# A change to a kernel

A Trainium2 kernel in Tile. Each change is traced through the code before it is run; then its result is given, and at the end why.

## The inputs

From the reference program:

~~~python
D_MODEL = 1024
BATCH = 1
SEQ = 1024
DEPTH = 1
D_INNER = 2 * D_MODEL
D_ATTN = D_INNER // 2
D_SSM = D_INNER - D_ATTN
SB_HEAD_DIM = 64
SB_HEADS = D_ATTN // SB_HEAD_DIM
SSM_HEAD_DIM = 64
SSM_HEADS = D_SSM // SSM_HEAD_DIM
SSM_GROUPS = 2
SSM_STATE = 128
CONV_WIDTH = 4
SSD_CHUNK = 128
Q_BLOCK = 128
NORM_EPS = 1e-6
D_XBC = D_SSM + 2 * SSM_GROUPS * SSM_STATE
D_PROJ = 4 * D_ATTN + D_XBC + SSM_HEADS + D_SSM
DT_MIN = 1e-3
DT_MAX = 1e-1
kernel_name = "hybrid_stickbreak_ssd_layer"
_drawn_inputs = setup_inputs
def setup_inputs(seed: int = 0) -> dict:
    key = jax.random.key(seed)
    ks = jax.random.split(key, 16)
    f = jnp.float32
    nrm = jax.random.normal
    x = nrm(ks[0], (BATCH, SEQ, D_MODEL), f)
    c = nrm(ks[1], (BATCH, D_MODEL), f)
    w_ada = nrm(ks[2], (DEPTH, D_MODEL, 3 * D_MODEL), f) * D_MODEL ** -0.5
    b_ada = 0.02 * nrm(ks[3], (DEPTH, 3 * D_MODEL), f)
    norm_in_gain = 1.0 + 0.1 * nrm(ks[4], (DEPTH, D_MODEL), f)
    w_in = nrm(ks[5], (DEPTH, D_MODEL, D_PROJ), f) * D_MODEL ** -0.5
    conv_w = nrm(ks[6], (DEPTH, CONV_WIDTH, D_XBC), f) * CONV_WIDTH ** -0.5
    conv_b = 0.02 * nrm(ks[7], (DEPTH, D_XBC), f)
    dt0 = jnp.exp(jax.random.uniform(ks[8], (DEPTH, SSM_HEADS), f, math.log(DT_MIN), math.log(DT_MAX)))
    dt_bias = dt0 + jnp.log(-jnp.expm1(-dt0))
    a_log = jnp.log(jax.random.uniform(ks[9], (DEPTH, SSM_HEADS), f, 1.0, 16.0))
    d_skip = 1.0 + 0.1 * nrm(ks[10], (DEPTH, SSM_HEADS), f)
    sb_norm_gain = 1.0 + 0.1 * nrm(ks[11], (DEPTH, D_ATTN), f)
    ssm_norm_gain = 1.0 + 0.1 * nrm(ks[12], (DEPTH, D_SSM), f)
    w_out = nrm(ks[13], (DEPTH, D_INNER, D_MODEL), f) * D_INNER ** -0.5
    norm_f_gain = 1.0 + 0.1 * nrm(ks[14], (D_MODEL,), f)
    return {"x": x, "c": c, "w_ada": w_ada, "b_ada": b_ada, "norm_in_gain": norm_in_gain,
            "w_in": w_in, "conv_w": conv_w, "conv_b": conv_b, "dt_bias": dt_bias,
            "a_log": a_log, "d_skip": d_skip, "sb_norm_gain": sb_norm_gain,
            "ssm_norm_gain": ssm_norm_gain, "w_out": w_out, "norm_f_gain": norm_f_gain}
def setup_inputs(seed=0):
    import zlib
    import numpy as np
    out = dict(_drawn_inputs(seed))
    spreads = {}
    factors = {'conv_b': 7.982, 'd_skip': 4.35}
    for name, (base, spread) in spreads.items():
        noise = np.random.default_rng([zlib.crc32(name.encode()), seed]).standard_normal(out[name].shape)
        drawn = base * np.exp(spread * noise) if base else spread * noise
        out[name] = jnp.asarray(drawn.astype(out[name].dtype))
    for name, factor in factors.items():
        out[name] = (out[name] * factor).astype(out[name].dtype)
    return out
~~~

## The kernel

This version passes the check below. Parts that the changes do not touch are left out, as marked.

~~~python
from contextlib import ExitStack
import concourse.bass as bass
import concourse.tile as tile
from concourse import mybir
from concourse.masks import make_identity
from concourse._compat import with_exitstack
F32 = mybir.dt.float32
F32R = mybir.dt.float32r
AF = mybir.ActivationFunctionType
ALU = mybir.AluOpType
AX = mybir.AxisListType
P = 128
S = 1024
D = 1024
KT = 8
TB = 8
HALF = 512
DP = 6672
EPS = 1e-6
C_Q, C_K, C_V, C_Z, C_XBC, C_DT, C_ZS = 0, 1024, 2048, 3072, 4096, 5632, 5648
@with_exitstack
def hybrid_layer_kernel(
# ... lines 23 to 40 left out
):
    nc = tc.nc
    pinned = [False]
    def K(ins):
        return tc.keep_in_program_order(ins) if pinned[0] else ins
    class Engine:
        def __init__(self, eng):
            self.eng = eng
        def __getattr__(self, name):
            op = getattr(self.eng, name)
            return lambda *args, **kw: K(op(*args, **kw))
    V, A, G, SP = Engine(nc.vector), Engine(nc.scalar), Engine(nc.gpsimd), Engine(nc.sync)
    T = nc.tensor
    cp = ctx.enter_context(tc.tile_pool(name="cp", bufs=1))
    hp = ctx.enter_context(tc.tile_pool(name="hp", bufs=1))
    wp = ctx.enter_context(tc.tile_pool(name="wp", bufs=2))
    sp = ctx.enter_context(tc.tile_pool(name="sp", bufs=2))
    dr = ctx.enter_context(tc.tile_pool(name="dr", bufs=1, space=bass.MemoryType.DRAM))
    pj = ctx.enter_context(tc.tile_pool(name="pj", bufs=2, space=bass.MemoryType.PSUM))
    pz = ctx.enter_context(tc.tile_pool(name="pz", bufs=4, space=bass.MemoryType.PSUM))
    pt = ctx.enter_context(tc.tile_pool(name="pt", bufs=1, space=bass.MemoryType.PSUM))
    pv = ctx.enter_context(tc.tile_pool(name="pv", bufs=1, space=bass.MemoryType.PSUM))
    uid = [0]
    def mk(pool, tag, shape, dtype=F32, bufs=None):
        uid[0] += 1
        kw = {} if bufs is None else {"bufs": bufs}
        return pool.tile(shape, dtype, tag=tag, name=f"{tag}_{uid[0]}", **kw)
    def const(name, shape, dtype=F32):
        return cp.tile(shape, dtype, tag=name, name=name)
    def big(dtype=F32):
        return mk(sp, "big", [P, S], dtype, bufs=8)
    def duo(dtype=F32):
        return mk(sp, "be", [P, 2, S], dtype, bufs=4)
    def bank(pool, tag):
        return mk(pool, tag, [P, HALF])
    rows = mk(sp, "cbm", [P, 2, P], bufs=2)[:, 0, :]
# ... lines 77 to 96 left out
        G.affine_select(out=tri, in_=ones, compare_op=ALU.is_ge, fill=0.0, base=0,
                        pattern=[[1, P]], channel_multiplier=-1)
        tmp4 = mk(sp, "st", [P, 4, P], bufs=2)
        trigt = tmp4[:, 0, :]
        G.affine_select(out=trigt, in_=ones, compare_op=ALU.is_gt, fill=0.0, base=0,
                        pattern=[[-1, P]], channel_multiplier=1)
# ... lines 103 to 124 left out
        cw = const("cw", [P, 60])
# ... lines 126 to 130 left out
    def run(gen):
        for _ in gen:
            pass
    def chain(*gens):
        for g_ in gens:
            yield from g_
    def weave(*parts, until_first=False):
        live = [[g_, tot, 0.0] for g_, tot in parts]
        head = live[0]
        while live if not until_first else head in live:
            it = min(live, key=lambda z: z[2] / z[1])
            try:
                it[2] += next(it[0])
            except StopIteration:
                live.remove(it)
    h_hi, h_lo = [None] * KT, [None] * KT
    def wtile(dtype, tag):
        return mk(wp, tag, [P, 544], dtype, bufs={"raw": 2, "whi": 4, "wlo": 4}[tag])
    def split(raw, n, room=None):
        hi, lo = room or (wtile(F32R, "whi")[:, :n], wtile(F32R, "wlo")[:, :n])
        if pinned[0]:
            V.tensor_copy(hi, raw[:, :n])
        else:
            A.copy(hi, raw[:, :n])
        G.tensor_tensor(lo, raw[:, :n], hi.bitcast(F32), op=ALU.subtract)
        return hi, lo
    def load_f(col, tag="raw"):
        return [load_piece(("f", col, g), tag) for g in range(2)]
    def split_f(halves):
        return [split(raw, HALF) for raw in halves]
    pieces, ready, raws, asked = [], [], [], []
    at = {"split": 0, "wide": 0, "done": 0}
    row = {}
    def load_piece(piece, tag="raw"):
        kind, a, g = piece[0], piece[1], piece[2]
        raw = wtile(F32, tag)
        if kind == "f":
            src = w_in[0][g * HALF:(g + 1) * HALF, a:a + P].rearrange("(k p) f -> p k f", p=P)
            SP.dma_start(raw[:, :HALF].rearrange("p (k f) -> p k f", f=P), src)
        elif kind == "v":
            src = w_in[0][2 * g * P:2 * (g + 1) * P, C_V + a * 256:C_V + (a + 1) * 256]
            SP.dma_start(raw[:, :HALF].rearrange("p (k f) -> p k f", f=256),
                         src.rearrange("(k p) f -> p k f", p=P))
        elif kind == "g":
            SP.dma_start(raw[:, :HALF], w_ada[0][a * P:(a + 1) * P, 2048 + g * HALF:2048 + (g + 1) * HALF])
        elif kind == "b":
            SP.dma_start(raw[0:1, :HALF], b_ada[:, 2048 + g * HALF:2048 + (g + 1) * HALF])
        else:
            src = piece[3][4 * g:4 * g + 4, :, a * P:(a + 1) * P]
            SP.dma_start(raw[:, :HALF].rearrange("p (k t) -> p k t", t=P), src.rearrange("k p t -> p k t"))
        return raw[:, :HALF]
    def load_upto(n):
        while len(raws) < min(len(pieces), n):
            asked.append(clock[0])
            raws.append(load_piece(pieces[len(raws)]))
    def ahead(now=False):
        n = at["split"]
        if n == len(pieces):
            return False
        load_upto(n + 1)
        if clock[0] < asked[n] + 3.5 and not now:
            return False
        kind, a, g = pieces[n][0], pieces[n][1], pieces[n][2]
        raw = raws[n]
        if kind in "gb":
            sl = slice(g * HALF, (g + 1) * HALF)
            if kind == "b":
                gate = row["sum"][0:1, sl]
                V.tensor_tensor(gate, gate, raw[0:1, :], op=ALU.add)
            elif a == 0:
                if g == 0:
                    row["sum"] = mk(sp, "sq", [P, S], bufs=2)
                V.tensor_scalar_mul(row["sum"][:, sl], raw, cact[:, 0:1])
            else:
                V.scalar_tensor_tensor(row["sum"][:, sl], raw, cact[:, a:a + 1], row["sum"][:, sl],
                                       op0=ALU.mult, op1=ALU.add)
        else:
            if at["wide"] - at["done"] == 5:
                return False
            room = [mk(sp, "st", [P, HALF], F32R, bufs=2) for _ in range(2)] if at["wide"] % 5 == 4 else None
            ready.append(split(raw, HALF, room))
            at["wide"] += 1
        at["split"] += 1
        after(2.0, lambda: load_upto(n + 3))
        return True
    def take(n):
        while len(ready) < n:
            assert ahead(True)
        got = ready[:n]
        del ready[:n]
        return got
    def used(n=1):
        at["done"] += n
    def mm_f(ps, wts, k, b):
        ws = slice(k % 4 * P, (k % 4 + 1) * P)
        whi, wlo = wts[k // 4]
        for n, (w, h) in enumerate(((whi, h_hi[k]), (whi, h_lo[k]), (wlo, h_hi[k]))):
            K(T.matmul(ps, w[:, ws], h[:, b * HALF:(b + 1) * HALF],
                       start=(k == 0 and n == 0), stop=(k == KT - 1 and n == 2)))
    def inproj_f(col, evac):
        wts = take(2) if pinned[0] else split_f(load_f(col))
        for b in range(2):
            ps = bank(pj, "pj")
            for k in range(KT):
                mm_f(ps, wts, k, b)
                if pinned[0]:
                    ahead()
                    if b and k % 4 == 3:
                        used()
                yield 0.7
            evac(b, ps)
    def inproj_v(vc, with_dt, v_tiles, dt_raw):
        n = 272 if with_dt else 256
        wts = {}
# ... lines 245 to 250 left out
                raw = wtile(F32, "raw")
# ... lines 252 to 279 left out
    def v_alloc():
        return [mk(sp, "v", [P, S], bufs=3) for _ in range(2)]
# ... lines 282 to 290 left out
    def load_x(i):
        xt[i] = big()
        SP.dma_start(xt[i], x[0, i * P:(i + 1) * P, :])
    def load_ada(k):
        pair = []
        for s in range(2):
# ... lines 297 to 299 left out
            elif n < 8:
                tag = f"h{'hl'[s]}{7 - k}"
                aw = hp.tile([P, 4, 2, P], F32, tag=tag, name=f"aw{n}")
# ... lines 303 to 313 left out
    first = []
# ... lines 315 to 325 left out
    def norm_x(i):
        junk = mk(sp, "om", [P, 1028], bufs=2)
        A.activation(junk[:, :S], xt[i], AF.Square, accum_out=ssq[:, i:i + 1])
        A.activation(rstd[:, i:i + 1], ssq[:, i:i + 1], AF.Sqrt, scale=1.0 / D, bias=eps_t[:, 0:1])
        V.reciprocal(rstd[:, i:i + 1], rstd[:, i:i + 1])
        V.tensor_scalar_mul(xt[i], xt[i], rstd[:, i:i + 1])
# ... lines 332 to 348 left out
    def modulate(k, hb):
        if hb == 0:
            h_hi[k] = hp.tile([P, S], F32R, tag=f"hh{k}", name=f"hh{k}")
            h_lo[k] = hp.tile([P, S], F32R, tag=f"hl{k}", name=f"hl{k}")
        ptt = bank(pt, "pt") if n_mod[0] % 2 else bank(pz, "pz")
# ... lines 354 to 356 left out
        sl = slice(hb * HALF, (hb + 1) * HALF)
        n_mod[0] += 1
        hf = hfs[:, n_mod[0] // 2 % 2, n_mod[0] % 2 * HALF:(n_mod[0] % 2 + 1) * HALF]
        A.activation(hf, ptt, AF.Identity, scale=gsc[:, k:k + 1], bias=shc[:, k:k + 1])
        V.tensor_copy(h_hi[k][:, sl], hf)
        (G if hb else V).tensor_tensor(h_lo[k][:, sl], hf, h_hi[k][:, sl].bitcast(F32), op=ALU.subtract)
    def mm_h(k, hb):
        ws = slice(k * P, (k + 1) * P)
        sl = slice(hb * HALF, (hb + 1) * HALF)
        for n, (w, h) in enumerate(((0, h_hi[k]), (1, h_hi[k]), (0, h_lo[k]))):
            for ps, wt in ((ps_c, first[0]), (ps_b, first[1])):
                K(T.matmul(ps[hb], wt[w][:, ws], h[:, sl],
                         start=(k == 0 and n == 0), stop=(k == KT - 1 and n == 2)))
    WARM = 24
# ... lines 371 to 377 left out
        whi, wlo = mk(sp, "sq", [P, S], F32R, bufs=2), wlos[:, n]
        for g, raw in enumerate(first[n]):
# ... lines 380 to 382 left out
        first[n] = (whi, wlo)
# ... lines 384 to 412 left out
    mm_h(KT - 1, 1)
    tri, trigt, acT, dtb, dcol, cw, aneg = late_consts()
    def conv_in(u, b, ps):
        A.copy(u[:, 3 + b * HALF:3 + (b + 1) * HALF], ps)
    def conv_buf():
        u = mk(sp, "om", [P, 1028], bufs=2)
        G.memset(u[:, 0:3], 0.0)
        return u
    def conv_post(j, u, dst):
        V.tensor_scalar(dst, u[:, 3:3 + S], cw[:, 36 + j:37 + j], cw[:, 48 + j:49 + j],
                        op0=ALU.mult, op1=ALU.add)
        for tap in range(2, -1, -1):
            V.scalar_tensor_tensor(dst, u[:, tap:tap + S], cw[:, 12 * tap + j:12 * tap + j + 1],
                                   dst, op0=ALU.mult, op1=ALU.add)
        th = mk(sp, "th", [P, S], bufs=1)
        A.activation(th, dst, AF.Tanh)
        V.scalar_tensor_tensor(dst, th, 1.0, dst, op0=ALU.add, op1=ALU.mult)
    def conv_tile(j, dst):
        box = []
        def evac(b, ps):
            if b == 0:
                box.append(conv_buf())
            conv_in(box[0], b, ps)
        yield from inproj_f(C_XBC + j * P, evac)
        conv_post(j, box[0], dst)
    u_d = dr.tile([KT, P, S], F32, tag="u_d", name="u_d")
    y_d = dr.tile([KT, P, S], F32, tag="y_d", name="y_d")
    sq_s = mk(sp, "sq", [P, S], bufs=2)
    xs = [None] * 8
    Cg, Bg = [None, None], [None, None]
    Cg[0] = mk(sp, "bc", [P, S], bufs=4)
    Bg[0] = mk(sp, "bc", [P, S], bufs=4)
    for j, ps, dst in ((10, ps_c, Cg[0]), (8, ps_b, Bg[0])):
        u = conv_buf()
        for b in range(2):
            conv_in(u, b, ps[b])
        conv_post(j, u, dst)
    v_cur = v_alloc()
    tmp3 = mk(sp, "st", [P, 4, P], bufs=2)
    dt_raw = tmp3[:, 3, :].rearrange("p (i h) -> p i h", h=16)
    run(inproj_v(0, True, v_cur, dt_raw))
    def xs_tiles(js):
        for j in js:
            xs[j] = big()
            yield from conv_tile(j, xs[j])
    def bc_tiles(g):
        Cg[g] = mk(sp, "bc", [P, S], bufs=4)
        yield from conv_tile(10 + g, Cg[g])
        Bg[g] = mk(sp, "bc", [P, S], bufs=4)
        yield from conv_tile(8 + g, Bg[g])
# ... lines 463 to 469 left out
    V.tensor_tensor(ex, ex, den, op=ALU.mult)
    usq = den
    V.tensor_tensor(usq, ex, ex, op=ALU.mult)
    ser = tmp3[:, 2, :]
    NT = 10
    V.tensor_scalar(ser, usq, 1.0 / (2 * NT + 1), 1.0 / (2 * NT - 1), op0=ALU.mult, op1=ALU.add)
    for n in range(NT - 2, -1, -1):
        V.tensor_tensor(ser, ser, usq, op=ALU.mult)
        V.tensor_scalar_add(ser, ser, 1.0 / (2 * n + 1))
    V.tensor_tensor(ser, ser, ex, op=ALU.mult)
    dt_t = const("dt_t", [P, TB, 16])
    dt_tf = dt_t.rearrange("p i h -> p (i h)")
    V.tensor_scalar(dt_tf, dt_f, 0.0, None, op0=ALU.max)
    V.scalar_tensor_tensor(dt_tf, ser, 2.0, dt_tf, op0=ALU.mult, op1=ALU.add)
    ld = tmp3[:, 1, :].rearrange("p (i h) -> p i h", h=16)
    ldf = ld.rearrange("p i h -> p (i h)")
    V.tensor_tensor(ld, dt_t, aneg.unsqueeze(1).broadcast_to([P, TB, 16]), op=ALU.mult)
    pr = bank(pt, "pt")
    K(T.matmul(pr[:, 0:P], tri, ldf, start=True, stop=True))
    K(T.matmul(pr[:, P:2 * P], trigt, ldf, start=True, stop=True))
    K(T.matmul(pr[:, 2 * P:3 * P], ldf, tri, start=True, stop=True))
    acum = const("acum", [P, TB, 16])
    V.tensor_copy(acum.rearrange("p i h -> p (i h)"), pr[:, 0:P])
    dte = const("dte", [P, TB, 16])
    A.activation(dte.rearrange("p i h -> p (i h)"), pr[:, P:2 * P], AF.Exp)
    V.tensor_copy(acT, pr[:, 2 * P:3 * P])
    acT_d = dr.tile([P, P], F32, tag="acT_d", name="acT_d")
    A.dma_start(acT_d, acT)
    run(xs_tiles(range(0, 4)))
    def ssd_group(g):
        Ct, Bt = Cg[g], Bg[g]
        st = None
        hs = slice(8 * g, 8 * g + 8)
        for ch in range(TB):
            ts_ = slice(ch * P, (ch + 1) * P)
            am = duo().rearrange("p u (h t) -> p u h t", t=P)
            abc, m = am[:, 0], am[:, 1]
            r0 = ch * 16 + 8 * g
            A.dma_start(abc, acT_d[r0:r0 + 8, :].unsqueeze(0).broadcast_to([P, 8, P]))
            for h in range(8):
                V.tensor_scalar(m[:, h, :], abc[:, h, :], acum[:, ch, 8 * g + h:8 * g + h + 1], 0.0,
                                op0=ALU.subtract, op1=ALU.min)
            A.activation(m, m, AF.Exp)
            A.activation(abc, abc, AF.Exp)
            cd = mk(sp, "cdy", [P, 8], bufs=2)
            V.tensor_copy(cd, abc[:, :, P - 1])
            pc = bank(pt, "pt")
            K(T.matmul(pc[:, 0:P], Bt[:, ts_], Ct[:, ts_], start=True, stop=True))
            K(T.transpose(pc[:, P:2 * P], Bt[:, ts_], ident))
            cbm = mk(sp, "cbm", [P, 2, P], bufs=2)
            V.tensor_tensor(cbm[:, 0, :], pc[:, 0:P], tri, op=ALU.mult)
            V.tensor_copy(cbm[:, 1, :], pc[:, P:2 * P])
            V.tensor_tensor(m, m, cbm[:, 0:1, :].broadcast_to([P, 8, P]), op=ALU.mult)
            px = bank(pz, "pz")
            for j in range(4):
                K(T.transpose(px[:, j * P:(j + 1) * P], xs[4 * g + j][:, ts_], ident))
            xd = mk(sp, "sq" if ch % 2 else "v", [P, 2, 8, 64], bufs=2 if ch % 2 else 3)
            V.tensor_tensor(xd[:, 0], px.rearrange("p (h r) -> p h r", r=64),
                            dt_t[:, ch, hs].unsqueeze(2).broadcast_to([P, 8, 64]), op=ALU.mult)
            py = bank(pz, "pz")
            if ch > 0:
                G.tensor_tensor(abc, abc, Ct[:, ts_].unsqueeze(1).broadcast_to([P, 8, P]), op=ALU.mult)
            for j in range(4):
                for e in range(2):
                    h = 2 * j + e
                    po = py[64 * e:64 * e + 64, j * P:(j + 1) * P]
                    K(T.matmul(po, xd[:, 0, h, :], m[:, h, :], start=True, stop=(ch == 0)))
                if ch > 0:
                    for e in range(2):
                        h = 2 * j + e
                        po = py[64 * e:64 * e + 64, j * P:(j + 1) * P]
                        K(T.matmul(po, st[:, h, :], abc[:, h, :], start=False, stop=True))
            for j in range(4):
                jj = 4 * g + j
# ... lines 544 to 559 left out
    def gate_ssm(j):
        box = []
        def evac(b, ps):
            if b == 0:
                box.append(mk(sp, "th", [P, S], bufs=1))
            th, sl = box[0], slice(b * HALF, (b + 1) * HALF)
            A.activation(th[:, sl], ps, AF.Tanh, scale=0.5)
            V.scalar_tensor_tensor(th[:, sl], th[:, sl], 1.0, ps, op0=ALU.add, op1=ALU.mult)
            V.tensor_tensor(xs[j][:, sl], xs[j][:, sl], th[:, sl], op=ALU.mult)
# ... lines 569 to 573 left out
    def gated(j):
        if j == 0:
            A.activation(sq_s, xs[j], AF.Square)
        else:
            sq = mk(sp, "th", [P, S], bufs=1) if pinned[0] else mk(sp, "om", [P, 1028], bufs=2)[:, :S]
            A.activation(sq, xs[j], AF.Square)
            G.tensor_tensor(sq_s, sq_s, sq, op=ALU.add)
        G.tensor_tensor(xs[j], xs[j], cols[:, 100 + j:101 + j].broadcast_to([P, S]), op=ALU.mult)
        if pinned[0]:
            after(6.0, lambda: SP.dma_start(u_d[j], xs[j]))
        else:
            SP.dma_start(u_d[j], xs[j])
    def row_rstd(sq, eps_i, name):
        pr_ = bank(pt, "pt")
        for i in range(TB):
            K(T.matmul(pr_[:, i:i + 1], sq[:, i * P:(i + 1) * P], ones[:, 0:1], start=True, stop=True))
        r = const(name, [P, TB])
        A.activation(r, pr_[:, 0:TB], AF.Sqrt, scale=1.0 / D, bias=eps_t[:, eps_i:eps_i + 1])
        V.reciprocal(r, r)
        return r
# ... lines 594 to 596 left out
    RATE = {"A": 1.1, "V": 0.8}
    def after(delay, fn):
        events.append((clock[0] + delay, fn))
    def pop(q):
        _, fn = late[q].pop(0)
        fn()
    def tick(us):
        clock[0] += us
        for q in "AV":
            credit[q] = credit[q] + us * RATE[q] if late[q] else 0.0
            while late[q] and credit[q] >= 0.0:
                credit[q] -= late[q][0][0]
                pop(q)
        for ev in sorted((e for e in events if e[0] <= clock[0]), key=lambda e: e[0]):
            events.remove(ev)
            ev[1]()
    def flush(q, upto):
        while not upto():
            pop(q)
            credit[q] = min(credit[q], 0.0)
    sq_a_box = []
    def qk(p, box):
        parts = []
        def evac(b, ps):
            if b == 0:
                parts.extend((big(F32R), big(F32R)))
            hi, lo = parts[-2:]
            sl = slice(b * HALF, (b + 1) * HALF)
            A.copy(hi[:, sl], ps)
            V.tensor_tensor(lo[:, sl], ps, hi[:, sl].bitcast(F32), op=ALU.subtract)
        for base in (C_Q, C_K):
            yield from inproj_f(base + p * P, evac)
        box[p] = parts
    zgs = {}
    def zgate_evac(p):
        def evac(b, ps):
            if b == 0:
                zgs[p] = mk(sp, "bc", [P, S], bufs=4)
            zg = zgs[p][:, b * HALF:(b + 1) * HALF]
            A.activation(zg, ps, AF.Sigmoid)
            V.scalar_tensor_tensor(zg, zg, cols[:, 92 + p:93 + p], ps, op0=ALU.mult, op1=ALU.mult)
        return evac
    def zgate(p):
        yield from inproj_f(C_Z + p * P, zgate_evac(p))
    GROUPS = {7: ((7, 0, 512), (7, 512, 512)), 6: ((6, 0, 512), (6, 512, 384)),
              5: ((5, 0, 384), (5, 384, 384)), 4: ((4, 0, 384), (4, 384, 256)),
              3: ((3, 0, 512), (2, 0, 384)), 1: ((1, 0, 256), (0, 0, 128))}
    ROUND = (("v", 2, -1), ("s", 7, 0), ("t", 1, -1), ("t", 0, -1), ("s", 6, 0), ("v", 0, -1), ("s", 5, 0),
             ("t", 7, 0), ("s", 4, 0), ("t", 6, 0), ("v", 6, 0), ("s", 3, 0), ("t", 5, 0), ("t", 4, 0),
             ("v", 4, 0), ("s", 1, 0), ("t", 3, 0), ("t", 2, 0))
    tiles, pav = {}, {}
    seq = {"made": 0, "scanned": [], "weights": set()}
    def scores(p, g):
        qh, ql, kh, kl = box[p]
        flush("A", lambda: not late["A"])
        n_ = seq["made"]
        flush("V", lambda: len(seq["scanned"]) >= n_ - 1)
        seq["made"] += 1
        for i in {i for i, _, _ in GROUPS[g]}:
            if i % 2 == 1:
                tiles[p, i // 2] = [duo(), duo()]
        oms = [mk(sp, "om", [P, 1028], bufs=2), mk(sp, "bc", [P, S], bufs=4)]
        parts = []
        for i, c0, cw_ in GROUPS[g]:
            zs = [bank(pz, "pz") for _ in range(2)]
            mw = max(cw_, 256)
            for n, (a, k_) in enumerate(((qh, kh), (qh, kl), (ql, kh))):
                for e in range(2):
                    r = slice(64 * e, 64 * e + 64)
                    K(T.matmul(zs[e][:, :mw], a[r, i * P:(i + 1) * P], k_[r, c0:c0 + mw],
                               start=(n == 0), stop=(n == 2)))
            parts.append((i, c0, cw_, zs))
        off = {}
        for i, _, _, _ in parts:
            off.setdefault(i, 0 if i == g else 512)
        def sigmoids(i, c0, cw_, z, e):
            W = (i + 1) * P
            last = c0 + cw_ == W
            be, om = tiles[p, i // 2][e][:, i % 2], oms[e][:, off[i] + c0:off[i] + c0 + cw_]
            A.activation(om, z[:, :cw_], AF.Sigmoid, scale=-0.125)
            A.activation(be[:, c0:c0 + cw_ - last], z[:, :cw_ - last], AF.Sigmoid, scale=0.125)
            if last:
                late["V"].append((0.75 + 1.9e-3 * (W - P), lambda: scan(i, e)))
                late["V"].append((0.25 + 0.95e-3 * W, lambda: weights(i, e)))
        def scan(i, e):
            W = (i + 1) * P
            om = oms[e][:, off[i]:off[i] + W]
            diag, rest = om[:, W - P:W][:, ::-1], om[:, 0:W - P][:, ::-1]
            V.tensor_tensor_scan(diag, diag, ident[:, ::-1], 0.0, op0=ALU.mult, op1=ALU.max)
            if i:
                V.tensor_tensor_scan(rest, rest, rest, om[:, W - P:W - P + 1],
                                     op0=ALU.mult, op1=ALU.bypass)
        def weights(i, e):
            W = (i + 1) * P
            be, om = tiles[p, i // 2][e][:, i % 2], oms[e][:, off[i]:off[i] + W]
            V.memset(be[:, W - 1:W], 0.0)
            V.tensor_tensor(be[:, :W - 1], be[:, :W - 1], om[:, 1:W], op=ALU.mult)
            seq["weights"].add((p, i, e))
            if e == 1 and i == parts[-1][0]:
                seq["scanned"].append((p, g))
        for e in range(2):
            for i, c0, cw_, zs in parts:
                cost = 0.3 + 1.6e-3 * cw_
                late["A"].append((cost, lambda i=i, c0=c0, cw_=cw_, z=zs[e], e=e: sigmoids(i, c0, cw_, z, e)))
        tick(1.8)
    bare = [False]
    def turned(p, i):
        for e in range(2):
            if (p, i, e) not in seq["weights"]:
                flush("A", lambda: (p, i, e) in seq["weights"] or not late["A"])
                flush("V", lambda: (p, i, e) in seq["weights"])
            be = tiles[p, i // 2][e][:, i % 2]
            for j0 in range(0, i + 1, 4):
                j1 = min(i + 1, j0 + 4)
                ptt = bank(pj, "pj") if bare[0] and (e + j0 // 4) % 2 else bank(pt, "pt")
                for j in range(j0, j1):
                    K(T.transpose(ptt[:, (j - j0) * P:(j - j0 + 1) * P], be[:, j * P:(j + 1) * P], ident))
                A.copy(be[:, j0 * P:j1 * P], ptt[:, :(j1 - j0) * P])
                tick(0.11 * (j1 - j0))
                fill(0.5 + 0.1 * (j1 - j0))
    def values(p, i0):
        tl, hb, q0 = tiles.pop((p, i0 // 2)), i0 // 4, i0 % 4
        if q0 == 2:
            pav[p] = bank(pv, "pv")
        for j in range(i0 + 2):
            u = int(j > i0)
# ... lines 723 to 726 left out
        if q0 == 2:
            return
        sl = slice(hb * HALF, (hb + 1) * HALF)
        if p == 0 and hb == 1:
            sq_a_box.append(mk(sp, "sq", [P, S], bufs=2))
        sq_a = sq_a_box[0]
        if p == 0:
            A.activation(sq_a[:, sl], pav[p], AF.Square)
        else:
            sq = mk(sp, "th", [P, S], bufs=1)
            A.activation(sq[:, sl], pav[p], AF.Square)
            G.tensor_tensor(sq_a[:, sl], sq_a[:, sl], sq[:, sl], op=ALU.add)
        V.tensor_tensor(zgs[p][:, sl], pav[p], zgs[p][:, sl], op=ALU.mult)
        if hb == 0:
            after(5.0, lambda: SP.dma_start(y_d[p], zgs[p]))
        tick(0.2 * i0 + 0.4)
    def gate_row():
        gate = row["sum"]
        for b in range(2):
            sl = slice(b * HALF, (b + 1) * HALF)
            pg = bank(pj, "pj")
            K(T.matmul(pg, ones, gate[:, sl], start=True, stop=True))
            A.copy(gate[:, sl], pg)
            yield 2.1
    def outproj(w_h, w_l, evac):
        yt = take(2)
        for b in range(2):
            ps = bank(pj, "pj")
            sl = slice(b * HALF, (b + 1) * HALF)
            for k in range(KT):
                if w_l is wo_l and not w_l[k]:
                    need_k[0](k)
                yh, yl = yt[k // 4]
                ks = slice(k % 4 * P, (k % 4 + 1) * P)
                for n, (y, w) in enumerate(((yh, w_h[k]), (yh, w_l[k]), (yl, w_h[k]))):
                    K(T.matmul(ps, y[:, ks], w[:, sl], start=(k == 0 and n == 0), stop=(k == KT - 1 and n == 2)))
                ahead()
                if b and k % 4 == 3:
                    used()
                yield 0.7
            evac(sl, ps)
    t2_d = dr.tile([TB, P, D], F32, tag="t2_d", name="t2_d")
    need_k = []
    wo_h, wo_l = [None] * KT, [None] * KT
    wa_h, wa_l = [None] * KT, [None] * KT
    def turn():
        wts = take(2)
        pss = [bank(pj, "pj") for _ in range(2)]
        for b in range(2):
            for k in range(KT):
                whi = wts[k // 4][0]
                K(T.matmul(pss[b], whi[:, k % 4 * P:(k % 4 + 1) * P], h_lo[k][:, b * HALF:(b + 1) * HALF],
                           start=(k == 0), stop=False))
                if k % 2:
                    ahead()
                if k % 4 == 3:
                    yield 0.93
        raw_w = [None] * KT
        for b in range(2):
            for k in range(KT):
                w2 = wts[k // 4]
                ws = slice(k % 4 * P, (k % 4 + 1) * P)
                for n in range(2):
                    K(T.matmul(pss[b], w2[n][:, ws], h_hi[k][:, b * HALF:(b + 1) * HALF],
                               start=False, stop=(k == KT - 1 and n == 1)))
                ahead()
                if b:
                    wo_h[k] = hp.tile([P, S], F32R, tag=f"hh{k}", name=f"woh{k}")
                    if k % 4 == 3:
                        used()
                else:
                    raw_w[k] = hp.tile([P, S], F32, tag=f"hl{k}", name=f"wor{k}") if k < 7 else big()
                    SP.dma_start(raw_w[k], w_out[0][1024 + k * P:1024 + (k + 1) * P, :])
                yield 0.47
            zgate_evac(7)(b, pss[b])
        def split_k(k):
            if wo_l[k]:
                return
            wo_l[k] = hp.tile([P, S], F32R, tag=f"hl{(k + 7) % 8}", name=f"wol{k}")
            split_wout(raw_w[k], wo_h[k], wo_l[k], (A, G))
        for k in range(KT):
            after(1.0 * k, lambda k=k: split_k(k))
        need_k.append(split_k)
    def split_wout(raw, hi, lo, hi_engs):
        for g, eng in enumerate(hi_engs):
            sl = slice(g * HALF, (g + 1) * HALF)
            (A.copy if eng is A else G.tensor_copy)(hi[:, sl], raw[:, sl])
            V.tensor_tensor(lo[:, sl], raw[:, sl], hi[:, sl].bitcast(F32), op=ALU.subtract)
    def out_ssm():
        x_at = {}
        def load_x2(i):
            x_at[i] = mk(sp, "big", [P, S], bufs=8) if i < 3 else mk(sp, "bc", [P, S], bufs=4)
            SP.dma_start(x_at[i], x[0, i * P:(i + 1) * P, :])
        load_x2(0)
        for i in range(TB):
            t3 = mk(sp, "v", [P, S], bufs=3)
            def evac(sl, ps):
                V.scalar_tensor_tensor(t3[:, sl], ps, rstds["s"][:, i:i + 1], row["sum"][:, sl],
                                       op0=ALU.mult, op1=ALU.mult)
            yield from outproj(wo_h, wo_l, evac)
            t2 = x_at.pop(i)
            G.tensor_tensor(t2, t2, t3, op=ALU.add)
            after(6.0, lambda t2=t2, i=i: SP.dma_start(t2_d[i], t2))
            if i + 1 < TB:
                load_x2(i + 1)
    box, vs = {}, {0: v_cur[0], 1: v_cur[1]}
    rstds = {}
    def v_next(p):
        tl = v_alloc()
        vs[p], vs[p + 1] = tl
        yield from inproj_v(p // 2, False, tl, None)
    def rows_s():
        rstds["s"] = row_rstd(sq_s, 1, "r_s")
        yield 0.9
    SIDES = (("z0", "g4", "g5", "g6", "g7", "q1"), ("z1", "q2", "r", "v2"), ("z2", "q3", "z3"), ("q4", "v4"),
             ("z4", "q5", "z5"), ("q6", "v6"), ("z6", "G", "q7", "t7"), ("o",))
    COST = {"z": 11.2, "g": 11.2, "q": 22.4, "r": 0.9, "v": 22.4, "t": 11.3, "G": 4.2, "o": 56.0}
    gates = [("g", k, g) for k in range(KT) for g in range(2)] + [("b", 0, 0), ("b", 0, 1)]
    gens, totals = [], []
    for p, side in enumerate(SIDES):
        todo = []
        for job in side:
            what, n = job[0], int(job[1:] or 0)
            todo.append({"z": lambda n=n: zgate(n), "g": lambda n=n: gate_ssm(n), "q": lambda n=n: qk(n, box),
                         "r": rows_s, "v": lambda n=n: v_next(n), "t": turn, "G": gate_row,
                         "o": out_ssm}[what])
            starts = {"z": [C_Z + n * P], "t": [C_Z + n * P], "g": [C_ZS + n * P],
# ... lines 854 to 861 left out
        if p == 5:
            pieces += gates
        gens.append(todo)
        totals.append(sum(COST[job[0]] for job in side))
    pieces += [("y", i, g, u_d) for i in range(TB) for g in range(2)]
    pieces += [("y", i, g, y_d) for i in range(TB) for g in range(2)]
    weave((ssd_group(0), 27.0), (chain(bc_tiles(1), xs_tiles(range(4, 8))), 62.0))
    weave((ssd_group(1), 27.0), (chain(*[gate_ssm(j) for j in range(4)], qk(0, box)), 63.0))
    load_upto(2)
    ahead(True), ahead(True)
    pinned[0] = True
    def side_all():
        for p, todo in enumerate(gens):
            for job in todo:
                for cost in job():
                    yield p, cost / totals[p], cost
    side = side_all()
    done, upto = [0.0], [0.1]
    def side_step():
        p, share, cost = next(side)
        done[0] = max(done[0], p) + share
        tick(cost)
    def count(what, i):
        if what == "s":
            return 4.0
        if what == "v":
            return 0.0
        return 2 * sum(0.5 + 0.1 * (min(i + 1, j0 + 4) - j0) for j0 in range(0, i + 1, 4))
    PER_PAIR = sum(count(what, i) for what, i, _ in ROUND)
    raw_a = [None] * KT
    def load_a(k, raw):
        raw_a[k] = raw
        SP.dma_start(raw, w_out[0][k * P:(k + 1) * P, :])
    def split_a(k, lo):
        wa_l[k] = lo()
        split_wout(raw_a[k], wa_h[k], wa_l[k], (A, A))
    def front():
        for k in range(4):
            load_a(k, big())
        for k in range(4):
            wa_h[k] = big(F32R)
            after(6.0 + 2.0 * k, lambda k=k: split_a(k, lambda: big(F32R) if k else mk(sp, "bc", [P, S], F32R, bufs=4)))
    def back(k):
        raw, hi = duo(), duo(F32R)
        wa_h[k], wa_h[k + 1] = hi[:, 0], hi[:, 1]
        lo = []
        def place(n):
            if k == 4:
                return mk(sp, "bc", [P, S], F32R, bufs=4) if n else big(F32R)
            if not lo:
                lo.append(duo(F32R))
            return lo[0][:, n]
        for n in range(2):
            after(2.0, lambda n=n: load_a(k + n, raw[:, n]))
            after(8.0 + 2.0 * n, lambda n=n: split_a(k + n, lambda: place(n)))
    def fill(share):
        upto[0] += share / PER_PAIR
        while done[0] < (min(upto[0], 7.0 - 1e-6) if bare[0] else upto[0]):
            side_step()
    for p in range(9):
        for what, i, before in ROUND:
            if not 0 <= p + before < 8:
                continue
            if what == "v":
                values(p + before, i)
            elif what == "t":
                turned(p + before, i)
            else:
                while p not in box:
                    side_step()
                scores(p, i)
                if (p, i) == (7, 7):
                    bare[0] = False
                    upto[0] = 7.0
                fill(4.0)
            if (p, what, i) == (6, "s", 1):
                while done[0] < 7.0 - 1e-6:
                    side_step()
                bare[0] = True
            if (p, what, i) == (7, "s", 1):
                front()
            if p == 8 and what == "v":
                back(4 if i else 6)
    def more(us):
        left = us
        for _, _, cost in side:
            tick(cost)
            left -= cost
            if left <= 0:
                return
    more(8.0)
    r_a = row_rstd(sq_a_box[0], 0, "r_a")
    gf_b = mk(sp, "v", [P, S], bufs=3)
    after(4.0, lambda: SP.dma_start(gf_b, norm_f_gain.unsqueeze(0).broadcast_to([P, D])))
    more(1e9)
    fs = const("fs", [P, TB])
    def load_t2(i):
        t2 = mk(sp, "om", [P, 1028], bufs=2)[:, :S]
        SP.dma_start(t2, t2_d[i])
        return t2
    def run_ticking(gen):
        for cost in gen:
            tick(cost)
    t2s = {0: load_t2(0)}
    for i in range(TB):
        t2 = t2s[i]
        r = mk(sp, "v", [P, S], bufs=3)
        sq = mk(sp, "th", [P, S], bufs=1)
        fi = fs[:, i:i + 1]
        if i < TB - 1:
            t2s[i + 1] = load_t2(i + 1)
            def evac(sl, ps):
                V.scalar_tensor_tensor(r[:, sl], ps, r_a[:, i:i + 1], row["sum"][:, sl],
                                       op0=ALU.mult, op1=ALU.mult)
                V.tensor_tensor(r[:, sl], r[:, sl], t2[:, sl], op=ALU.add)
            run_ticking(outproj(wa_h, wa_l, evac))
            def finish(r=r, sq=sq, fi=fi, i=i):
                V.reciprocal(fi, fi)
                V.scalar_tensor_tensor(r, r, fi, gf_b, op0=ALU.mult, op1=ALU.mult)
                after(3.0, lambda: SP.dma_start(out[0, i * P:(i + 1) * P, :], r))
            A.activation(sq, r, AF.Square, accum_out=fi)
            A.activation(fi, fi, AF.Sqrt, scale=1.0 / D, bias=eps_t[:, 0:1])
            after(3.0, finish)
            continue
        part = const("part", [P, 3])
        yt = take(2)
        cuts = ((0, 512), (512, 768), (768, 1024))
        for n, (c0, c1) in enumerate(cuts):
            ps = bank(pj, "pj")
            for k in range(KT):
                yh, yl = yt[k // 4]
                ks = slice(k % 4 * P, (k % 4 + 1) * P)
                for m, (y, w) in enumerate(((yh, wa_h[k]), (yh, wa_l[k]), (yl, wa_h[k]))):
                    K(T.matmul(ps[:, :c1 - c0], y[:, ks], w[:, c0:c1],
                               start=(k == 0 and m == 0), stop=(k == KT - 1 and m == 2)))
                tick(0.7)
            sl = slice(c0, c1)
            V.scalar_tensor_tensor(r[:, sl], ps[:, :c1 - c0], r_a[:, i:i + 1], row["sum"][:, sl],
                                   op0=ALU.mult, op1=ALU.mult)
            V.tensor_tensor(r[:, sl], r[:, sl], t2[:, sl], op=ALU.add)
            A.activation(sq[:, sl], r[:, sl], AF.Square, accum_out=part[:, n:n + 1])
            if n == 0:
                V.tensor_tensor(r[:, sl], r[:, sl], gf_b[:, sl], op=ALU.mult)
            if n == 1:
                V.tensor_tensor(part[:, 0:1], part[:, 0:1], part[:, 1:2], op=ALU.add)
        V.tensor_tensor(fi, part[:, 0:1], part[:, 2:3], op=ALU.add)
        A.activation(fi, fi, AF.Sqrt, scale=1.0 / D, bias=eps_t[:, 0:1])
# ... lines 1009 to 1014 left out
_INS = ["x", "c", "w_ada", "b_ada", "norm_in_gain", "w_in", "conv_w", "conv_b", "dt_bias", "a_log",
        "d_skip", "sb_norm_gain", "ssm_norm_gain", "w_out", "norm_f_gain"]
_OUTS = [((1, S, D), "float32")]
def kernel(**inputs):
# ... lines 1019 to 1025 left out
    for name in _INS:
        a = _np.ascontiguousarray(inputs[name])
        arrays[f"in_{name}_dram"] = a
        args.append(nc.dram_tensor(f"in_{name}_dram", a.shape, _mybir.dt.from_np(a.dtype), kind="ExternalInput").ap())
    for i, (shape, dtype) in enumerate(_OUTS):
        dt = _mybir.dt.from_np(_np.dtype(dtype))
        args.append(nc.dram_tensor(f"out_{i}_dram", shape, dt, kind="ExternalOutput").ap())
# ... lines 1033 to 1038 left out
~~~

## The check

Each version is built for the chip and then run in the instruction-level simulator with its race detector on. The run must end, and the outputs must be finite and agree with the reference within bounds. A version can fail by a data race, a semaphore race, a deadlock, NaN or inf, wrong values, a read of memory that it has not written, or a refusal by the build. The simulator fills memory that was never written with NaN and refuses most reads of bytes that still belong to an earlier tile. Tile gives a tile its slot at its first write; tiles of one tag take their slots in the order in which the code first writes them, while other ready work may be reordered; a deadlock over slots is found when the kernel is built.

## Change 1, to the kernel above

~~~diff
--- before.py
+++ after.py
@@ -160,7 +160,7 @@
         return [split(raw, HALF) for raw in halves]
     pieces, ready, raws, asked = [], [], [], []
     at = {"split": 0, "wide": 0, "done": 0}
-    row = {}
+    row, stored = {}, set()
     def load_piece(piece, tag="raw"):
         kind, a, g = piece[0], piece[1], piece[2]
         raw = wtile(F32, tag)
@@ -176,6 +176,7 @@
         elif kind == "b":
             SP.dma_start(raw[0:1, :HALF], b_ada[:, 2048 + g * HALF:2048 + (g + 1) * HALF])
         else:
+            assert piece[3] is u_d or stored == set(range(8))
             src = piece[3][4 * g:4 * g + 4, :, a * P:(a + 1) * P]
             SP.dma_start(raw[:, :HALF].rearrange("p (k t) -> p k t", t=P), src.rearrange("k p t -> p k t"))
         return raw[:, :HALF]
@@ -419,8 +420,7 @@
         G.memset(u[:, 0:3], 0.0)
         return u
     def conv_post(j, u, dst):
-        V.tensor_scalar(dst, u[:, 3:3 + S], cw[:, 36 + j:37 + j], cw[:, 48 + j:49 + j],
-                        op0=ALU.mult, op1=ALU.add)
+        A.activation(dst, u[:, 3:3 + S], AF.Identity, scale=cw[:, 36 + j:37 + j], bias=cw[:, 48 + j:49 + j])
         for tap in range(2, -1, -1):
             V.scalar_tensor_tensor(dst, u[:, tap:tap + S], cw[:, 12 * tap + j:12 * tap + j + 1],
                                    dst, op0=ALU.mult, op1=ALU.add)
@@ -507,9 +507,9 @@
             r0 = ch * 16 + 8 * g
             A.dma_start(abc, acT_d[r0:r0 + 8, :].unsqueeze(0).broadcast_to([P, 8, P]))
             for h in range(8):
-                V.tensor_scalar(m[:, h, :], abc[:, h, :], acum[:, ch, 8 * g + h:8 * g + h + 1], 0.0,
-                                op0=ALU.subtract, op1=ALU.min)
-            A.activation(m, m, AF.Exp)
+                A.activation(m[:, h, :], abc[:, h, :], AF.Relu, scale=-1.0,
+                             bias=acum[:, ch, 8 * g + h:8 * g + h + 1])
+            A.activation(m, m, AF.Exp, scale=-1.0)
             A.activation(abc, abc, AF.Exp)
             cd = mk(sp, "cdy", [P, 8], bufs=2)
             V.tensor_copy(cd, abc[:, :, P - 1])
@@ -699,7 +699,6 @@
                 cost = 0.3 + 1.6e-3 * cw_
                 late["A"].append((cost, lambda i=i, c0=c0, cw_=cw_, z=zs[e], e=e: sigmoids(i, c0, cw_, z, e)))
         tick(1.8)
-    bare = [False]
     def turned(p, i):
         for e in range(2):
             if (p, i, e) not in seq["weights"]:
@@ -708,7 +707,7 @@
             be = tiles[p, i // 2][e][:, i % 2]
             for j0 in range(0, i + 1, 4):
                 j1 = min(i + 1, j0 + 4)
-                ptt = bank(pj, "pj") if bare[0] and (e + j0 // 4) % 2 else bank(pt, "pt")
+                ptt = bank(pt, "pt")
                 for j in range(j0, j1):
                     K(T.transpose(ptt[:, (j - j0) * P:(j - j0 + 1) * P], be[:, j * P:(j + 1) * P], ident))
                 A.copy(be[:, j0 * P:j1 * P], ptt[:, :(j1 - j0) * P])
@@ -738,7 +737,7 @@
             G.tensor_tensor(sq_a[:, sl], sq_a[:, sl], sq[:, sl], op=ALU.add)
         V.tensor_tensor(zgs[p][:, sl], pav[p], zgs[p][:, sl], op=ALU.mult)
         if hb == 0:
-            after(5.0, lambda: SP.dma_start(y_d[p], zgs[p]))
+            after(3.0, lambda: (SP.dma_start(y_d[p], zgs[p]), stored.add(p)))
         tick(0.2 * i0 + 0.4)
     def gate_row():
         gate = row["sum"]
@@ -748,87 +747,93 @@
             K(T.matmul(pg, ones, gate[:, sl], start=True, stop=True))
             A.copy(gate[:, sl], pg)
             yield 2.1
-    def outproj(w_h, w_l, evac):
+    def outproj(w_h, w_l, evac, first=None):
         yt = take(2)
         for b in range(2):
-            ps = bank(pj, "pj")
+            ps = first if first is not None and b == 0 else bank(pj, "pj")
             sl = slice(b * HALF, (b + 1) * HALF)
             for k in range(KT):
-                if w_l is wo_l and not w_l[k]:
-                    need_k[0](k)
                 yh, yl = yt[k // 4]
                 ks = slice(k % 4 * P, (k % 4 + 1) * P)
-                for n, (y, w) in enumerate(((yh, w_h[k]), (yh, w_l[k]), (yl, w_h[k]))):
-                    K(T.matmul(ps, y[:, ks], w[:, sl], start=(k == 0 and n == 0), stop=(k == KT - 1 and n == 2)))
+                for n, (y, w) in enumerate(((yh, w_h), (yh, w_l), (yl, w_h))):
+                    K(T.matmul(ps, y[:, ks], w(k, b), start=(k == 0 and n == 0), stop=(k == KT - 1 and n == 2)))
                 ahead()
                 if b and k % 4 == 3:
                     used()
                 yield 0.7
             evac(sl, ps)
     t2_d = dr.tile([TB, P, D], F32, tag="t2_d", name="t2_d")
-    need_k = []
-    wo_h, wo_l = [None] * KT, [None] * KT
+    wo_h, wo_l = [None] * KT, {}
     wa_h, wa_l = [None] * KT, [None] * KT
     def turn():
         wts = take(2)
         pss = [bank(pj, "pj") for _ in range(2)]
-        for b in range(2):
-            for k in range(KT):
-                whi = wts[k // 4][0]
-                K(T.matmul(pss[b], whi[:, k % 4 * P:(k % 4 + 1) * P], h_lo[k][:, b * HALF:(b + 1) * HALF],
-                           start=(k == 0), stop=False))
-                if k % 2:
-                    ahead()
+        RATE["V"] = 0.35
+        raw = {}
+        for k in range(KT):
+            for b in range(2):
+                K(T.matmul(pss[b], wts[k // 4][0][:, k % 4 * P:(k % 4 + 1) * P],
+                           h_lo[k][:, b * HALF:(b + 1) * HALF], start=(k == 0), stop=False))
+            g, q = k // 4, k % 4
+            t = hp.tile([P, 2, HALF], F32, tag=f"hl{k}", name=f"wor{k}")
+            for u in range(2):
+                raw[2 * q + u, g] = t[:, u]
+                r0 = 1024 + (2 * q + u) * P
+                SP.dma_start(t[:, u], w_out[0][r0:r0 + P, g * HALF:(g + 1) * HALF])
+            ahead()
+            yield 0.47
+        def split_w(k, g, hi_eng, lo_eng):
+            hi = wo_h[k][:, g * HALF:(g + 1) * HALF]
+            if k % 2 == 0:
+                wo_l[k // 2, g] = (hp.tile([P, 2, HALF], F32R, tag=f"hl{k // 2}", name=f"wol{k}") if g else
+                                   mk(sp, "big", [P, 2, HALF], F32R, bufs=8))
+            lo = wo_l[k // 2, g][:, k % 2]
+            (A.copy if hi_eng is A else G.tensor_copy)(hi, raw[k, g])
+            lo_eng.tensor_tensor(lo, raw[k, g], hi.bitcast(F32), op=ALU.subtract)
+        for k, b in [(k, b) for k in range(6) for b in range(2)] + [(6, 0), (7, 0), (6, 1), (7, 1)]:
+            for n in range(2):
+                K(T.matmul(pss[b], wts[k // 4][n][:, k % 4 * P:(k % 4 + 1) * P],
+                           h_hi[k][:, b * HALF:(b + 1) * HALF], start=False, stop=(k == KT - 1 and n == 1)))
+            ahead()
+            if b:
+                wo_h[k] = hp.tile([P, S], F32R, tag=f"hh{k}", name=f"woh{k}")
+                split_w(k, 0, A, V)
                 if k % 4 == 3:
-                    yield 0.93
-        raw_w = [None] * KT
-        for b in range(2):
-            for k in range(KT):
-                w2 = wts[k // 4]
-                ws = slice(k % 4 * P, (k % 4 + 1) * P)
-                for n in range(2):
-                    K(T.matmul(pss[b], w2[n][:, ws], h_hi[k][:, b * HALF:(b + 1) * HALF],
-                               start=False, stop=(k == KT - 1 and n == 1)))
-                ahead()
-                if b:
-                    wo_h[k] = hp.tile([P, S], F32R, tag=f"hh{k}", name=f"woh{k}")
-                    if k % 4 == 3:
-                        used()
-                else:
-                    raw_w[k] = hp.tile([P, S], F32, tag=f"hl{k}", name=f"wor{k}") if k < 7 else big()
-                    SP.dma_start(raw_w[k], w_out[0][1024 + k * P:1024 + (k + 1) * P, :])
-                yield 0.47
-            zgate_evac(7)(b, pss[b])
-        def split_k(k):
-            if wo_l[k]:
-                return
-            wo_l[k] = hp.tile([P, S], F32R, tag=f"hl{(k + 7) % 8}", name=f"wol{k}")
-            split_wout(raw_w[k], wo_h[k], wo_l[k], (A, G))
+                    used()
+            yield 0.47
+            if k == KT - 1:
+                zgate_evac(7)(b, pss[b])
+        RATE["V"] = 0.8
         for k in range(KT):
-            after(1.0 * k, lambda k=k: split_k(k))
-        need_k.append(split_k)
-    def split_wout(raw, hi, lo, hi_engs):
-        for g, eng in enumerate(hi_engs):
+            after(0.8 * k, lambda k=k: split_w(k, 1, G if k % 2 else A, V if k % 2 else G))
+    def split_wout(raw, hi, lo):
+        for g in range(2):
             sl = slice(g * HALF, (g + 1) * HALF)
-            (A.copy if eng is A else G.tensor_copy)(hi[:, sl], raw[:, sl])
+            A.copy(hi[:, sl], raw[:, sl])
             V.tensor_tensor(lo[:, sl], raw[:, sl], hi[:, sl].bitcast(F32), op=ALU.subtract)
+    def hl_tile(n, name, dtype):
+        return hp.tile([P, S], dtype, tag=f"hl{n}", name=name)
     def out_ssm():
         x_at = {}
         def load_x2(i):
-            x_at[i] = mk(sp, "big", [P, S], bufs=8) if i < 3 else mk(sp, "bc", [P, S], bufs=4)
+            x_at[i] = hl_tile(4 + i % 2, f"x{i}", F32) if i < 4 else mk(sp, "v", [P, S], bufs=3)
             SP.dma_start(x_at[i], x[0, i * P:(i + 1) * P, :])
-        load_x2(0)
         for i in range(TB):
-            t3 = mk(sp, "v", [P, S], bufs=3)
+            t3 = []
             def evac(sl, ps):
-                V.scalar_tensor_tensor(t3[:, sl], ps, rstds["s"][:, i:i + 1], row["sum"][:, sl],
+                if not t3:
+                    t3.append(mk(sp, "v", [P, S], bufs=3))
+                V.scalar_tensor_tensor(t3[0][:, sl], ps, rstds["s"][:, i:i + 1], row["sum"][:, sl],
                                        op0=ALU.mult, op1=ALU.mult)
-            yield from outproj(wo_h, wo_l, evac)
+            yield from outproj(lambda k, b: wo_h[k][:, b * HALF:(b + 1) * HALF],
+                               lambda k, b: wo_l[k // 2, b][:, k % 2], evac, None if i else bank(pz, "pz"))
+            if not x_at:
+                load_x2(i)
             t2 = x_at.pop(i)
-            G.tensor_tensor(t2, t2, t3, op=ALU.add)
+            G.tensor_tensor(t2, t2, t3[0], op=ALU.add)
             after(6.0, lambda t2=t2, i=i: SP.dma_start(t2_d[i], t2))
             if i + 1 < TB:
-                load_x2(i + 1)
+                after(8.0, lambda i=i: load_x2(i + 1))
     box, vs = {}, {0: v_cur[0], 1: v_cur[1]}
     rstds = {}
     def v_next(p):
@@ -840,7 +845,7 @@
         yield 0.9
     SIDES = (("z0", "g4", "g5", "g6", "g7", "q1"), ("z1", "q2", "r", "v2"), ("z2", "q3", "z3"), ("q4", "v4"),
              ("z4", "q5", "z5"), ("q6", "v6"), ("z6", "G", "q7", "t7"), ("o",))
-    COST = {"z": 11.2, "g": 11.2, "q": 22.4, "r": 0.9, "v": 22.4, "t": 11.3, "G": 4.2, "o": 56.0}
+    COST = {"z": 11.2, "g": 11.2, "q": 22.4, "r": 0.9, "v": 22.4, "t": 11.3, "G": 4.2, "o": 36.0}
     gates = [("g", k, g) for k in range(KT) for g in range(2)] + [("b", 0, 0), ("b", 0, 1)]
     gens, totals = [], []
     for p, side in enumerate(SIDES):
@@ -894,20 +899,20 @@
         SP.dma_start(raw, w_out[0][k * P:(k + 1) * P, :])
     def split_a(k, lo):
         wa_l[k] = lo()
-        split_wout(raw_a[k], wa_h[k], wa_l[k], (A, A))
+        split_wout(raw_a[k], wa_h[k], wa_l[k])
     def front():
         for k in range(4):
-            load_a(k, big())
-        for k in range(4):
+            load_a(k, hl_tile(4 + k, f"war{k}", F32))
             wa_h[k] = big(F32R)
-            after(6.0 + 2.0 * k, lambda k=k: split_a(k, lambda: big(F32R) if k else mk(sp, "bc", [P, S], F32R, bufs=4)))
+            after(6.0 + 2.0 * k, lambda k=k: split_a(k, lambda: hl_tile(3 + k, f"wal{k}", F32R) if k else
+                                                     mk(sp, "bc", [P, S], F32R, bufs=4)))
     def back(k):
         raw, hi = duo(), duo(F32R)
         wa_h[k], wa_h[k + 1] = hi[:, 0], hi[:, 1]
         lo = []
         def place(n):
             if k == 4:
-                return mk(sp, "bc", [P, S], F32R, bufs=4) if n else big(F32R)
+                return mk(sp, "bc", [P, S], F32R, bufs=4) if n else hl_tile(7, "wal4", F32R)
             if not lo:
                 lo.append(duo(F32R))
             return lo[0][:, n]
@@ -916,7 +921,7 @@
             after(8.0 + 2.0 * n, lambda n=n: split_a(k + n, lambda: place(n)))
     def fill(share):
         upto[0] += share / PER_PAIR
-        while done[0] < (min(upto[0], 7.0 - 1e-6) if bare[0] else upto[0]):
+        while done[0] < upto[0]:
             side_step()
     for p in range(9):
         for what, i, before in ROUND:
@@ -930,14 +935,11 @@
                 while p not in box:
                     side_step()
                 scores(p, i)
-                if (p, i) == (7, 7):
-                    bare[0] = False
-                    upto[0] = 7.0
                 fill(4.0)
             if (p, what, i) == (6, "s", 1):
-                while done[0] < 7.0 - 1e-6:
+                while done[0] < 7.0 + 5.6 / totals[7]:
                     side_step()
-                bare[0] = True
+                upto[0] = done[0]
             if (p, what, i) == (7, "s", 1):
                 front()
             if p == 8 and what == "v":
@@ -974,7 +976,8 @@
                 V.scalar_tensor_tensor(r[:, sl], ps, r_a[:, i:i + 1], row["sum"][:, sl],
                                        op0=ALU.mult, op1=ALU.mult)
                 V.tensor_tensor(r[:, sl], r[:, sl], t2[:, sl], op=ALU.add)
-            run_ticking(outproj(wa_h, wa_l, evac))
+            run_ticking(outproj(lambda k, b: wa_h[k][:, b * HALF:(b + 1) * HALF],
+                                lambda k, b: wa_l[k][:, b * HALF:(b + 1) * HALF], evac))
             def finish(r=r, sq=sq, fi=fi, i=i):
                 V.reciprocal(fi, fi)
                 V.scalar_tensor_tensor(r, r, fi, gf_b, op0=ALU.mult, op1=ALU.mult)
~~~

### Trace

1. Hunks, in order.
 - `stored` set, plus an assert before `y_d` loads.
 - `conv_post`: the first tap becomes an ACT Identity with `[P,1]` scale and bias.
 - `ssd_group`: eight `tensor_scalar` become Relu(-x+a), then Exp with scale -1.
 - `bare` removed; `turned` uses only the `pt` bank.
 - `y_d` store delay goes from 5 to 3 and records `p`.
 - `outproj` takes callables for its weights, and an optional first bank.
 - `turn` is rewritten: tags `hl0..7`, `hh0..7`, `big`.
 - `out_ssm`: x rows 0..3 go to `hl4`/`hl5`, later rows to `v`; first bank from `pz`; loads delayed by 8.
 - `COST["o"]` goes from 56 to 36.
 - `front`/`back`: tags `hl4..hl7`.
 - The pair loop: 8 steps of `out_ssm` are run early, and `upto` is reset.

2. ACT rewrites. ACTIVATE computes func(scale*in+bias), so Identity gives u*w+b, as before. Relu(a-x) equals -min(x-a,0), and Exp with scale -1 restores exp(min(x-a,0)). The operands are `[P,1]` fp32 columns in SBUF. The values match; this closes.

3. `turn`, first loop. `pss` holds both `pj` banks, with one start per bank at k=0. After both halves read `h_lo[k]`, `hl{k}` is reused for raw. For k=0..3, g=0 and rows 2q, 2q+1 go to `hl0..3`; for k=4..7, g=1 goes to `hl4..7`. All 16 `(row, half)` keys are written.

4. `turn`, second loop. Order: (0,0),(0,1)...(5,1),(6,0),(7,0),(6,1),(7,1). `wo_h[k]` takes `hh{k}` only at b=1, after both reads of `h_hi[k]`. Bank 0 stops at (7,0) and bank 1 at (7,1), each after its k=6 part, and the evacuation comes at k==7. `used()` is called at (3,1) and (7,1). The g=1 lows take `hl{k//2}`, whose g=0 raws were read in this loop. This closes.

5. Do the four `big` lows block? Eight slots hold the four tiles of `box[6]` and the four of `box[7]`, so the first low waits for `scores(6,1)`. By `fill`, round 6 starts at upto 0.1+6-2.6/43.2 = 6.040 (PER_PAIR = 24+19.2 = 43.2). `turn` starts at 6+37.8/49.1 = 6.770, and its tenth step, the first `split_w`, runs once upto exceeds 6.856. Before the last chunk of t4, upto is 6.855; after it, 6.869. So the low is emitted after every t4 transpose and before `scores(6,1)`. VectorE stalls there. The matmuls of `scores(6,1)` need banks freed by ACT sigmoids of group 3, and those need no later VectorE work. The margin is thin, but the printed order closes it.

6. Early `out_ssm`. The bank from `pz` is held until `evac` of b=0, in the ninth step. The loop to `7.0 + 5.6 / totals[7]` runs eight steps of 0.7/36. Could `scores(7,7)`, which wants four banks, meet it still held? Before that come t3 and t2 of pair 6, worth 3.4/43.2*36 = 2.8 us or about four steps, so `evac` is emitted first. Keys `wo_l[k//2,1]` are made at 0.8k us after `turn` ends, while the b=1 reads start at 5.6 us. Closed.

7. The `stored` assert. Piece index 16 is loaded only after u_d piece 14 is split, and `at["wide"] - at["done"] == 5` holds that back until tile 4 of `out_ssm` is done. `values(7,0)` falls near step 67 (step 8 below gives 60 at `front`, then 3.4+2.6 shares), when at most 13 u_d halves can be split. The store 3 us later adds 7 in time on this count.

8. `hl4`/`hl5` between `out_ssm` and `front`. Pool `hp` has bufs=1, so each tag has one slot. x0, x2 take `hl4`; x1, x3 take `hl5`. `front` writes `war0` in `hl4` and `war1` in `hl5` with `SP.dma_start`. How far is `out_ssm` when `front` runs? After the early loop, `upto[0] = done[0]` = 7+8*0.7/36. From there to the end of `fill(4.0)` at (7,"s",1), the shares are t3,t2 of pair 6 (3.4) plus round 7 up to and including s1 (39.8). That is 43.2/43.2 = 1.0 exactly, i.e. 36 us or 52 more steps. `front` therefore runs after about step 60.

9. Each tile is 16 steps, so step 60 is i=3, b=1, k=3. Has x3 been loaded? `after(8.0, lambda i=i: load_x2(i + 1))` for x3 is queued as step 49 begins. Twelve steps tick 8.4 us, and `tick(1.8)` in `scores(7,1)` and those in `turned` add more, so the load is issued before `front`. x3 is thus in `hl5`.

10. Has x3 been let go? No. `G.tensor_tensor(t2, t2, t3[0], op=ALU.add)` for i=3 comes as step 65 begins, and `after(6.0, ... SP.dma_start(t2_d[i], t2))` is issued still 6 us later. Both come after `front`. x2 is different: its store was queued at step 49 and issued 6 us on, before `front`, so `war0` gets its slot.

11. Then `load_a(1, hl_tile(5,...))` issues a write to `hl5` on SP that must wait until x3's last reader finishes. That reader is the store of `t2_d[3]`, also issued through `SP`, later in the code. `pinned[0]` is True, so `K` returns `tc.keep_in_program_order(ins)` and the store may not pass the load. The Trainium skill's DMA page says that semaphore waits happen on the issuing sequencer before dispatch, so the waiting load holds up SP. The load waits for the store and the store waits behind the load. Could step 9 slip so that x3 comes after `war1`? That needs fewer than 8 us over twelve steps plus the extra ticks, which does not happen.

12. Remaining places. The `v` tag holds `t3` and x rows from 4 on beside `vs[7]`, which is released by `values(7,0)`. `back`'s `hl_tile(7,"wal4")` follows `war3`, read by its split. Neither is met before step 11. The left-out lines of `values` and `ssd_group` do not touch `hl5`.

13. Weighing: the arithmetic changes and `turn` hold up; step 5 is narrow but closes. The `hl5` slot cycle between x3's store and `war1`'s load, both on SP in fixed order, follows from the emission counts with several steps to spare. Forecast: a slot deadlock, found when the kernel is built.

Verdict before the run: it deadlocks (chance of passing: 14 in 100).

### Result

The version deadlocked.

~~~text
DeadlockException: Deadlock detected!
Tile war1_9075 (needed by I-9076, InstDMACopy from kernel.py::51) is waiting for a slot of tag 'hl5' of pool 'hp' (bufs=1); all of that tag's slots are held by x3_9012.
Tile pj_1407_9285 (needed by I-9286, InstMatmult from kernel.py::759) is waiting for a slot of tag 'pj' of pool 'pj' (bufs=2); all of that tag's slots are held by pj_1386_9143, pj_1398_9217.
If the tiles on a line above must be live at the same time, raise bufs= for their tag or give some of them another tag.
  line 1036, in kernel: with _tile.TileContext(nc, schedule_with_timeline_sim=True) as tc:
~~~

## Trying a fix

Steps 8 to 11 found it: war1_9075 waits for the one `hl5` slot, held by x3_9012, whose store follows that load in SP's fixed order. The `pj` line is likely the backlog behind it. Row 3 must leave `hl5`, so it joins rows 4 to 7 on `v`.

~~~diff
--- before.py
+++ after.py
@@ -817,5 +817,5 @@
         x_at = {}
         def load_x2(i):
-            x_at[i] = hl_tile(4 + i % 2, f"x{i}", F32) if i < 4 else mk(sp, "v", [P, S], bufs=3)
+            x_at[i] = hl_tile(4 + i % 2, f"x{i}", F32) if i < 3 else mk(sp, "v", [P, S], bufs=3)
             SP.dma_start(x_at[i], x[0, i * P:(i + 1) * P, :])
         for i in range(TB):
~~~

`war1` then follows x1, whose store was issued long before `front`, and `war0` still follows x2. On `v` the three slots hold vs[7], one `t3` and x3; vs[6] is free after `values(6,0)`, and x3's store is queued at 6 against 8 for x4's load. The emission clock does not change. The remaining risk is a later fault that this one hid: `wal4` in `hl7` follows the split of `war3` by only about 0.3 us. Chance of passing: 83 in 100.

The patched version passed the check.

The pass confirms that moving row 3 off `hl5` is enough, as forecast; the patched version was not run on a chip. It cures the fault, adds no order beyond `v`'s slots, and gives up only row 3's place in `hl5`. "Row 3 must leave `hl5`" is too strong: `front` could issue war1's load after x3's store. The pass does not measure the 0.3 us margin before `wal4`.

## Why change 1 failed

The rule comes from the code: pool `hp` has `bufs=1`, so a tag's next tile waits for the last access of the one before, and pinned instructions pass through `tc.keep_in_program_order(ins)`. That last access has to be emitted before the next tile's first write when both are DMAs on `SP`. Before the change, the x rows and the raws of `front` lay in `big` and `bc`, and neither used an `hl` tag.

On a chip. The build stops while the instructions are being ordered, so no program exists and nothing reaches a chip.

The trace in hindsight. The forecast was right. Steps 8 to 11 decided it and hold on a recount: PER_PAIR is 43.2, 52 steps follow the first 8, and row 3's add comes as step 65 begins.

The patched version keeps `turn`, the early `out_ssm` steps, the `stored` assert and the ACT rewrites, so its run bears out that the places closed in steps 2 to 7 do not fail the check. Step 12 set aside the left-out lines of `values` and `ssd_group`; the verdict did not rest on them. Its "Neither is met before step 11" is wrong for the `v` tag: the first `t3` is written in the ninth step of `out_ssm`, long before `front`, and the x rows from 4 on come later.

To carry over. When a change lets two streams share a tag with one slot, count how far the first has run when the second's load is emitted. If the access that frees the slot comes later on the same engine, and both are kept in program order there, the build deadlocks.
